# A change to a kernel

A Trainium2 kernel in raw Bass. Each change is traced through the code before it is run; then its result is given, and at the end why.

## The inputs

From the reference program:

~~~python
D_MODEL = 1024
BATCH = 1
SEQ = 512
DEPTH = 2
N_MEM = 256
EPS = 1e-6
POOL_WINDOWS = (2, 4, 8, 16)
POOL_MAX_W = max(POOL_WINDOWS)
POOL_GROUPS = len(POOL_WINDOWS)
POOL_WIDTH = D_MODEL // 2
POOL_GROUP_DIM = POOL_WIDTH // POOL_GROUPS
SGU_WIDTH = D_MODEL // 2
SGU_GROUPS = 4
SGU_GROUP_DIM = SGU_WIDTH // SGU_GROUPS
SGU_CHUNK = 128
EVEN_IN = POOL_WIDTH + 2 * SGU_WIDTH
DIL_HEADS = 8
DIL_HEAD_DIM = 64
DIL_WIDTH = DIL_HEADS * DIL_HEAD_DIM
DIL_PAIRS = ((128, 1), (512, 4), (2048, 16))
DIL_BLOCK = 128
ROPE_THETA = 500000.0
ROPE_DIM = DIL_HEAD_DIM // 4
RET_HEADS = 4
RET_HEAD_DIM = 128
RET_WIDTH = RET_HEADS * RET_HEAD_DIM
RET_CHUNK = 128
RET_THETA = 10000.0
ODD_SIZES = (DIL_WIDTH, DIL_WIDTH, DIL_WIDTH, RET_WIDTH, RET_WIDTH, RET_WIDTH, RET_WIDTH)
ODD_IN = sum(ODD_SIZES)
XATTN_HEADS = 4
XATTN_HEAD_DIM = D_MODEL // XATTN_HEADS
D_FF = -(-8 * D_MODEL // (3 * 256)) * 256
N_EVEN = (DEPTH + 1) // 2
N_ODD = DEPTH // 2
_drawn_inputs = setup_inputs
def setup_inputs(seed: int = 0) -> dict:
    key = jax.random.key(seed)
    ks = iter(jax.random.split(key, 32))
    f32 = jnp.float32
    def normal(shape, fan_in):
        return jax.random.normal(next(ks), shape, f32) * (fan_in ** -0.5)
    def gain(shape):
        return 1.0 + 0.02 * jax.random.normal(next(ks), shape, f32)
    return {
        "x": jax.random.normal(next(ks), (BATCH, SEQ, D_MODEL), f32),
        "mem": jax.random.normal(next(ks), (BATCH, N_MEM, D_MODEL), f32),
        "even_mix_norm": gain((N_EVEN, D_MODEL)),
        "even_w_in": normal((N_EVEN, D_MODEL, EVEN_IN), D_MODEL),
        "pool_w": normal((N_EVEN, POOL_GROUPS, POOL_GROUP_DIM, POOL_GROUP_DIM), POOL_GROUP_DIM),
        "pool_scale": gain((N_EVEN, POOL_WIDTH)),
        "sgu_norm": gain((N_EVEN, SGU_WIDTH)),
        "sgu_w": normal((N_EVEN, SGU_GROUPS, SGU_CHUNK, SGU_CHUNK), SGU_CHUNK),
        "sgu_b": gain((N_EVEN, SGU_GROUPS, SGU_CHUNK)),
        "even_w_out": normal((N_EVEN, POOL_WIDTH + SGU_WIDTH, D_MODEL), POOL_WIDTH + SGU_WIDTH),
        "odd_mix_norm": gain((N_ODD, D_MODEL)),
        "odd_w_in": normal((N_ODD, D_MODEL, ODD_IN), D_MODEL),
        "odd_w_out": normal((N_ODD, DIL_WIDTH + RET_WIDTH, D_MODEL), DIL_WIDTH + RET_WIDTH),
        "xattn_norm": gain((DEPTH, D_MODEL)),
        "mem_norm": gain((DEPTH, D_MODEL)),
        "xattn_wq": normal((DEPTH, D_MODEL, D_MODEL), D_MODEL),
        "xattn_wkv": normal((DEPTH, D_MODEL, 2 * D_MODEL), D_MODEL),
        "xattn_wo": normal((DEPTH, D_MODEL, D_MODEL), D_MODEL),
        "ffn_norm": gain((DEPTH, D_MODEL)),
        "ffn_w_gate_up": normal((DEPTH, D_MODEL, 2 * D_FF), D_MODEL),
        "ffn_w_down": normal((DEPTH, D_FF, D_MODEL), D_FF),
        "final_norm": gain((D_MODEL,)),
    }
def setup_inputs(seed=0):
    import zlib
    import numpy as np
    out = dict(_drawn_inputs(seed))
    spreads = {}
    factors = {'even_mix_norm': 3.057,
     'pool_scale': 4.463,
     'sgu_norm': 8.0,
     'sgu_b': 6.559,
     'odd_mix_norm': 4.555,
     'xattn_norm': 8.0,
     'mem_norm': 8.0,
     'ffn_norm': 3.24,
     'final_norm': 2.754}
    for name, (base, spread) in spreads.items():
        noise = np.random.default_rng([zlib.crc32(name.encode()), seed]).standard_normal(out[name].shape)
        drawn = base * np.exp(spread * noise) if base else spread * noise
        out[name] = __import__('jax').numpy.asarray(drawn.astype(out[name].dtype))
    for name, factor in factors.items():
        out[name] = (out[name] * factor).astype(out[name].dtype)
    return out
~~~

## The kernel

This version passes the check below. Parts that the changes do not touch are left out, as marked.

~~~python
from contextlib import ExitStack
import numpy as np
import concourse.bass as bass
from concourse import mybir
F32 = mybir.dt.float32
F32R = mybir.dt.float32r
ACT = mybir.ActivationFunctionType
ALU = mybir.AluOpType
AX = mybir.AxisListType
P = 128
D = 1024
S = 512
M = 256
KT = D // P
TT = S // P
MT = M // P
# ... lines 17 to 24 left out
PAD = 16
DIL_H, RET_H, X_H = 8, 4, 4
# ... lines 27 to 30 left out
U_KV = 2 * KT
# ... lines 32 to 34 left out
MIX_UNIT = (U_KV, KV_UNIT[1] - U_MIX1)
X_UNIT = (U_KV + U_MIX0, KV_UNIT[1] + U_KV)
# ... lines 37 to 40 left out
A_K, A_XV, A_KV = 0, 8, 12
A_Q, A_XO, A_O, A_X = 0, 8, 16, 24
A_DN, A_F = 2 * FT, 2 * FT + KT
KV_ACC = (0, A_KV + A_MIX0 + A_X + A_F + B_MIX1)
MIX_ACC = (A_KV, KV_ACC[1] - B_MIX1)
X_ACC = (A_KV + A_MIX0, KV_ACC[1] + A_KV)
F_ACC = tuple(a + A_X for a in X_ACC)
C_EVEN, C_ODD, C_XN, C_FN, C_MN, C_PS, C_ALL = 0, 8, 16, 32, 48, 64, 68
X_ORDER = (("xs", 0), ("xs", 1), ("xt", 0), ("xs", 2), ("xt", 1), ("xs", 3), ("xt", 2), ("xt", 3))
def aux_plan():
    who, at = [], {}
    def add(name, s):
        at[name] = len(who)
        who.extend(s)
    add("mem", "vvvv")
    add("mem row", "v")
    add("x", "a" * 8)
    add(("row", 0), "v")
    for layer in range(LAYERS):
        if layer:
            add(("mean", 3), "v")
            add(("row", 3), "v")
            add(("ds", 0), "vvvv")
            add(("ds", 1), "vvvv")
            for h in range(DIL_H):
                add(("dt", h), "aaa")
                if h + 2 < DIL_H:
                    add(("ds", h + 2), "vvvv")
            add(("rs", 0), "vvv")
            order_ret(lambda h: add(("rs", h), "vvv"), lambda h: None, lambda h: add(("rt", h), "v"))
# ... lines 71 to 77 stand in the diff
    add(("mean", 6), "v")
    return who, at
def order_ret(scores, values, turn):
# ... lines 81 to 94 left out
def program(nc, d):
    who, aux_at = aux_plan()
    with ExitStack() as ctx:
        def sem(name):
            return ctx.enter_context(nc.semaphore(name))
        def fixed(name, shape, dt=F32):
            return ctx.enter_context(nc.sbuf_tensor(name, shape, dt))
        base = (nc.sbuf_base + 31) // 32 * 32
        fixed("arena", [P, 120 * 256])
        def at(name, kib, shape, dt=F32):
            return nc.alloc_sbuf_tensor_at(name, shape, dt, offset=int(base + kib * 1024))
        act_hi = at("act_hi", 0, [P, FT, S], F32R)
        act_lo = at("act_lo", 44, [P, FT, S], F32R)
# ... lines 108 to 130 stand in the diff
        cs_r = at("cs_r", 32, [P, 2, S])
        decay012 = at("decay012", 32, [P, 3, S])
        band = at("band", 38, [P, S])
# ... lines 134 to 142 left out
        y_tok = at("y_tok", 88, [P, TT, D])
        hT = fixed("hT", [P, KT, S])
        raw = fixed("raw", [P, RING, UW])
        w_hi = fixed("w_hi", [P, RING, UW], F32R)
        w_lo = fixed("w_lo", [P, RING, UW], F32R)
# ... lines 148 to 153 stand in the diff
        rstd_mrow = fixed("rstd_mrow", [P, M])
        ident = fixed("ident", [P, P])
        ones = fixed("ones", [P, P])
        vecs = fixed("vecs", [P, C_ALL])
        invcnt = fixed("invcnt", [P, 4, PAD])
        mean_w = fixed("mean_w", [P, 1])
        mexp = fixed("mexp", [P, TT])
        ssq = fixed("ssq", [P, TT])
        ssq_m = fixed("ssq_m", [P, MT])
        ssq_v = fixed("ssq_v", [P, TT])
        var_e = fixed("var_e", [P, TT])
        var_m = fixed("var_m", [P, MT])
        var_v = fixed("var_v", [P, TT])
        rstd_tok = fixed("rstd_tok", [P, TT])
        rstd_m = fixed("rstd_m", [P, MT])
# ... lines 169 to 176 left out
        accs = [ctx.enter_context(nc.psum_tensor(f"acc{i}", [P, 512], F32)) for i in range(4)]
        auxs = [ctx.enter_context(nc.psum_tensor(f"aux{i}", [P, 512], F32)) for i in range(4)]
# ... lines 179 to 183 left out
        acc_drained = sem("acc_drained")
        aux_done = sem("aux_done")
        aux_free_v = sem("aux_free_v")
        aux_free_a = sem("aux_free_a")
# ... lines 188 to 195 left out
        x_sq = sem("x_sq")
        sq_ready = sem("sq_ready")
        sq_added = sem("sq_added")
        uhi_ready = sem("uhi_ready")
        u_ready = sem("u_ready")
# ... lines 201 to 206 stand in the diff
        vgelu = sem("vgelu")
        vsq = sem("vsq")
        vn_ready = sem("vn_ready")
# ... lines 210 to 235 left out
        def aux_free(eng, t):
            if t >= 4:
                w = who[t - 4]
                eng.wait_ge(aux_free_v if w == "v" else aux_free_a, who[:t - 3].count(w))
        def slot_free(eng, n, i=None):
            ends, count = used[n]
            eng.wait_ge(acc_done if ends else unit_used, lin(count, i, RING))
        PHX, PHM1 = (8, 24), 16
# ... lines 244 to 249 stand in the diff
            return who[:t + 1].count("a")
        def decay(h):
            return decay012[:, h, :] if h < 3 else sqsum[:, :]
# ... lines 253 to 262 left out
        def kv_used(a):
            rows_used(a + A_K, KT)
            cols_used(a + A_XV, MT)
            cols_used(a + A_XV + MT, MT)
        for layer in range(LAYERS):
            a = MIX_ACC[layer]
            if layer == 0:
                kv_used(KV_ACC[0])
# ... lines 271 to 273 left out
            else:
# ... lines 275 to 282 left out
                kv_used(KV_ACC[1])
            rows_used(X_ACC[layer] + A_Q, KT)
# ... lines 285 to 291 left out
        def _(sp):
            sp.dma_start(mem_tok[:, :, 0:D // 2], mem_rows[:, :, 0:D // 2]).then_inc(mem_in, 16)
# ... lines 294 to 297 left out
            for t in range(TT):
                sp.dma_start(x_tok[:, t, :], d["x"][0, t * P:(t + 1) * P, :]).then_inc(x_in, 16)
            sp.dma_start(sgu_g[:, :], d["sgu_g"]).then_inc(c0_in, 16)
            sp.dma_start(sgu_b[:, :, :], d["sgu_b"].rearrange("p (g t) -> p g t", g=4)).then_inc(c0_in, 16)
            sp.dma_start(ws_t[:, :, :], d["ws_t"]).then_inc(c0_in, 16)
            sp.dma_start(pool_w[:, :, :], d["pool_w"]).then_inc(c0_in, 16)
# ... lines 304 to 314 left out
        def _(act):
            def split(n, i=None):
# ... lines 317 to 322 left out
                act.activation(w_hi[:, s, :], raw[:, s, :], ACT.Copy).then_inc(hi_ready, 1)
            def residual(norm, j, gcol, t):
                act.wait_ge(acc_drained, t + 1)
                dst = sqsum[:, :] if j == 0 else tmp[:, j % 2, :]
                if j >= 3:
                    act.wait_ge(sq_added, 6 * (norm - 1) + j - 2)
                act.activation(dst, hT[:, j, :], ACT.Square).then_inc(sq_ready, 1)
                if gcol is not None:
                    act.activation(u_hi[:, j, :], hT[:, j, :], ACT.Copy, scale=vecs[:, gcol + j:gcol + j + 1])\
                        .then_inc(uhi_ready, 1)
            def mem_hi_part(layer, j):
# ... lines 334 to 339 stand in the diff
            act.dma_start(mem_tok[:, :, D // 2:], mem_rows[:, :, D // 2:]).then_inc(mem_in, 16)
            act.dma_start(vecs[:, :], d["vecs"]).then_inc(mem_in, 16)
# ... lines 342 to 344 left out
            for n in range(1, LEAD):
                split(n)
# ... lines 347 to 368 stand in the diff
            for t in range(TT):
                act.wait_ge(acc_drained, a0 + A_V + t + 1)
                act.activation(vn[:, t, :], vn[:, t, :], ACT.Gelu_apprx_tanh).then_inc(vgelu, 1)
                act.wait_ge(vgelu, t + 1)
                if t == 0:
                    act.wait_ge(x_sq, TT + MT)
                else:
                    act.wait_ge(vsq, t)
                act.activation(junk[:, 0:S], vn[:, t, :], ACT.Square, accum_out=ssq_v[:, t:t + 1]).then_inc(vsq, 1)
                split(u0 + t + 4 + LEAD)
            for g in range(4):
                split(u0 + g + 8 + LEAD)
                act.wait_ge(acc_drained, a0 + A_U + g + 1)
                act.activation(uu[:, g, :], uu[:, g, :], ACT.Gelu_apprx_tanh).then_inc(ugelu, 1)
            for g in range(4):
                act.wait_ge(acc_done, a0 + A_POOL + g + 1)
                y_hi_part(g, accs[(a0 + A_POOL + g) % 4][:, :], scale=vecs[:, C_PS + g:C_PS + g + 1])
            for g in range(4):
                act.wait_ge(y_full, g + 1)
                y_hi_part(4 + g, tmp[:, g % 2, :])
# ... lines 389 to 395 left out
            def cross_attention(layer):
                a0, u0 = X_ACC[layer], X_UNIT[layer]
                def exps(h):
                    for q in range(TT):
                        act.wait_ge(max_ready, XMAX[layer] + 2 * h + q // 2 + 1)
                        t = aux_at["xs", layer, h] + q // 2
                        ins = act.activation(xp[:, h % 2, q, :], auxs[t % 4][:, (q % 2) * M:(q % 2 + 1) * M], ACT.Exp,
                                             bias=nmax[:, h % 2, q:q + 1], accum_out=psums[:, h % 2, q:q + 1])
                        if q % 2:
                            ins.then_inc(aux_free_a, 1)
                def turned(h):
# ... lines 407 to 424 stand in the diff
                turned(2)
                parts(1)
                turned(3)
                parts(2)
                parts(3)
                out_phase(layer, 3 * layer + 2, u0 + KT, a0 + A_O, C_FN + 8 * layer)
            def ffn(layer):
# ... lines 432 to 435 left out
                def group(g, i=None):
                    for e in range(2):
# ... lines 438 to 442 left out
                        if g or e:
                            idx = pair - 1 if i is None else i * 2 + (pair - 1)
                            act.activation(act_hi[:, idx, :], tmp[:, 2 + (pair - 1) % 2, :], ACT.Copy).then_inc(ahi_ready, 1)
                        if not g and not e:
                            split(n + 1 + LEAD)
                        act.wait_ge(acc_drained, lin(a0 + 2 * pair + 1, i, 4))
                        act.activation(tmp[:, e, :], tmp[:, e, :], ACT.Silu).then_inc(silu_ready, 1)
# ... lines 450 to 456 left out
                act.activation(act_hi[:, FT - 1, :], tmp[:, 3, :], ACT.Copy).then_inc(ahi_ready, 1)
# ... lines 458 to 462 left out
            def odd_mixer():
# ... lines 464 to 468 left out
                def partners(r, t, far):
                    act.wait_ge(acc_drained, t + 1)
# ... lines 471 to 483 left out
                def turned(h):
                    for e, (o, w) in enumerate(((0, 512), (512, 512), (1024, 256))):
                        t = aux_at["dt", h] + e
                        act.wait_ge(aux_done, t + 1)
                        act.activation(dpt[:, o:o + w], auxs[t % 4][:, 0:w], ACT.Copy).then_inc(aux_free_a, 1)
                def side(place):
# ... lines 490 to 493 left out
                    else:
                        act.wait_ge(acc_drained, a0 + B_D + c + 1)
# ... lines 496 to 505 left out
                for h in range(DIL_H):
                    turned(h)
                    first, second = side_units(h)
                    side(first)
                    if h % 2:
                        t = a0 + B_D + 2 * h
                        act.wait_ge(acc_done, t + 1)
                        y_hi_part(h // 2, accs[t % 4][:, :])
# ... lines 514 to 521 left out
                for h in range(RET_H):
                    act.wait_ge(aux_free_v, freed_v(aux_at["rt", h]))
                    y_hi_part(4 + h, tmp[:, 2 + h % 2, :])
            out_phase(0, 1, MIX_UNIT[0] + U_OUT0, MIX_ACC[0] + A_OUT0, C_XN)
            cross_attention(0)
            ffn(0)
            odd_mixer()
# ... lines 529 to 534 stand in the diff
            act.wait_ge(rstd_ready, ROUND[6] + 1)
            for t in range(1, TT, 2):
                act.activation(y_tok[:, t, :], y_tok[:, t, :], ACT.Copy, scale=rstd_tok[:, t:t + 1])\
                    .then_inc(out_ready_a, 1)
        @block.gpsimd
        def _(pool):
            pool.memset(ones[:, :], 1.0).then_inc(const_set, 1)
            pool.memset(mean_w[:, :], 1.0 / D).then_inc(const_set, 1)
            pool.memset(mexp[:, :], -0.5).then_inc(const_set, 1)
            pool.memset(a_pad[:, :, 0:PAD], 0.0).then_inc(const_set, 1)
# ... lines 545 to 547 left out
            def norm_power(norm):
                pool.wait_ge(aux_free_v, freed_v(aux_at["mean", norm]))
                power(rstd_tok[:, :], var_e[:, :], TT)
            def add_squares(norm):
                for j in range(1, KT - 1):
# ... lines 553 to 556 left out
                    pool.tensor_tensor(sqsum[:, :], sqsum[:, :], tmp[:, j % 2, :], ALU.add).then_inc(sq_added, 1)
            pool.wait_ge(var_ready, 1)
            power(rstd_m[:, :], var_m[:, :], MT)
# ... lines 560 to 562 left out
            pool.affine_select(out=ws_t[:, :, :], in_=ws_t[:, :, :], compare_op=ALU.is_ge, fill=0.0, base=0,
                               pattern=[[0, 4], [1, P]], channel_multiplier=-1).then_inc(ws_masked, 1)
            steps = 0
            for g, win in enumerate(WINDOWS):
                pool.wait_ge(acc_drained, MIX_ACC[0] + A_A + g + 1)
# ... lines 568 to 589 left out
            for layer in range(LAYERS):
                if layer:
                    add_squares(3)
                    norm_power(3)
                    for r in range(16):
                        dst = (tq_d if r < 4 else tk_d)[:, r % 4, :] if r < 8 else tq[:, r - 8, :]
                        pool.wait_ge(rot_half, r + 1)
                        pool.tensor_tensor(dst, dst, tmp[:, 2 + r % 2, :], ALU.add).then_inc(rot_ready, 1)
# ... lines 598 to 607 left out
        def _(dve):
# ... lines 609 to 620 left out
            def acc(t):
                return accs[t % 4]
# ... lines 623 to 635 left out
            def mean_to_var(norm):
                t = aux_at["mean", norm]
                dve.wait_ge(aux_done, t + 1)
                dve.tensor_scalar(var_e[:, :], auxs[t % 4][:, 0:TT], EPS, None, ALU.add).then_inc(aux_free_v, 1)
# ... lines 640 to 645 left out
            def make_row(norm):
                t = aux_at["row", norm]
                dve.wait_ge(aux_done, t + 1)
                dve.tensor_copy(rstd_row[:, :], auxs[t % 4][:, :]).then_inc(aux_free_v, 1)
                dve.wait_ge(aux_free_v, freed_v(t))
            def scaled(t, dst, sems=None, f=None):
# ... lines 652 to 654 left out
                else:
                    ins = dve.scalar_tensor_tensor(out=dst, in0=acc(t)[:, :], scalar=f, in1=rstd_row[:, :],
                                                   op0=ALU.mult, op1=ALU.mult)
                ins.then_inc(acc_drained, 1)
            def scaled_tok(t, dst, i):
                dve.wait_ge(acc_done, t + 1)
                dve.tensor_scalar(dst, acc(t)[:, :], rstd_tok[:, i:i + 1], None, ALU.mult).then_inc(acc_drained, 1)
            def mem_lo_part(layer, j):
                c = C_MN + 8 * layer + j
                dve.wait_ge(mhi_ready, 8 * layer + j + 1)
                dve.scalar_tensor_tensor(out=mem_lo[:, j, :], in0=memT[:, j, :], scalar=vecs[:, c:c + 1],
                                         in1=mem_hi[:, j, :].bitcast(F32), op0=ALU.mult, op1=ALU.subtract)\
                    .then_inc(mlo_ready, 1)
            def out_tile(j):
                k = aux_at["out"] + j
                if j == 0:
                    dve.wait_ge(fin_in, 16)
                w = slice(j * P, (j + 1) * P)
                dve.wait_ge(aux_done, k + 1)
                dve.tensor_tensor(y_tok[:, :, w], auxs[k % 4][:, :].rearrange("p (t f) -> p t f", t=TT),
                                  fin_g[:, w].rearrange("p (a f) -> p a f", a=1).broadcast_to([P, TT, P]),
                                  ALU.mult).then_inc(aux_free_v, 1)
            def residual_phase(layer, norm, a0, u0, per, gcol, with_mem=False):
                for j in range(KT):
# ... lines 679 to 681 left out
                    dve.tensor_tensor(hT[:, j, :], hT[:, j, :], acc(a0 + j)[:, :], ALU.add).then_inc(acc_drained, 1)
# ... lines 683 to 689 left out
                if gcol is not None:
                    u_lo_part(norm, KT - 1, gcol)
            def kv_drain(layer, j):
# ... lines 693 to 704 stand in the diff
                dve.tensor_copy(memT[:, 2 * t:2 * t + 2, :], auxs[k % 4][:, :].rearrange("p (a b) -> p a b", a=2))\
                    .then_inc(aux_free_v, 1)
                if t == 0:
                    split(0)
            dve.wait_ge(aux_free_v, freed_v(aux_at["mem"] + 3))
# ... lines 710 to 713 left out
            dve.wait_ge(x_sq, MT)
            dve.tensor_scalar(var_m[:, :], ssq_m[:, :], 1.0 / D, EPS, ALU.mult, ALU.add).then_inc(var_ready, 1)
            for j in range(KT):
                split(j + LEAD)
                if j == 0:
                    dve.wait_ge(rstd_ready, 1)
                    for t in range(MT):
                        ins = dve.tensor_scalar(diag[:, t * P:(t + 1) * P], ident[:, :], rstd_m[:, t:t + 1], None,
                                                ALU.mult)
                    ins.then_inc(diag_ready, 1)
                if j == 1:
                    t = aux_at["mem row"]
                    dve.wait_ge(aux_done, t + 1)
                    dve.tensor_copy(rstd_mrow[:, :], auxs[t % 4][:, 0:M]).then_inc(aux_free_v, 1)
                    dve.wait_ge(aux_free_v, freed_v(t))
# ... lines 729 to 734 stand in the diff
                        .then_inc(var_ready, 1)
# ... lines 736 to 747 stand in the diff
                if n == 0:
                    make_row(0)
            for t in range(TT):
                scaled_tok(a0 + A_V + t, vn[:, t, :], t)
            def pooled(g):
                win = WINDOWS[g]
                dve.wait_ge(win_ready, g + 1)
                n1 = step(dve.tensor_tensor(tmp[:, 2, 0:PAD], wsum[:, 2, PAD:2 * PAD], invcnt[:, g, :], ALU.mult))
                dve.scalar_tensor_tensor(out=a_pad[:, g, 2 * PAD:PAD + S], in0=wsum[:, 2, 2 * PAD:PAD + S], scalar=1.0 / win,
                                         in1=a_pad[:, g, 2 * PAD:PAD + S], op0=ALU.mult, op1=ALU.subtract)
                dve.wait_ge(dve_step, n1)
                dve.tensor_tensor(a_pad[:, g, PAD:2 * PAD], tmp[:, 2, 0:PAD], a_pad[:, g, PAD:2 * PAD], ALU.subtract)\
# ... lines 760 to 762 left out
            for g in range(4):
                split(u0 + 4 + g + LEAD)
                scaled(a0 + A_A + g, a_pad[:, g, PAD:PAD + S])
                if g == 0:
                    dve.wait_ge(vsq, TT)
                    dve.tensor_scalar(var_v[:, :], ssq_v[:, :], 1.0 / S, EPS, ALU.mult, ALU.add)\
                        .then_inc(var_ready, 1)
                if g == 1:
                    dve.wait_ge(rstd_ready, 3)
                    for t in range(TT):
                        dve.scalar_tensor_tensor(out=vn[:, t, :], in0=vn[:, t, :], scalar=rstd_v[:, t:t + 1],
                                                 in1=sgu_g[:, :], op0=ALU.mult, op1=ALU.mult).then_inc(vn_ready, 1)
# ... lines 775 to 778 left out
            for g in range(4):
                t = a0 + A_POOL + g
                y_lo_part(g, acc(t)[:, :], g + 1, acc_drained, scale=vecs[:, C_PS + g:C_PS + g + 1])
            for g in range(4):
# ... lines 783 to 786 left out
                dve.tensor_tensor(tmp[:, g % 2, :].rearrange("p (n t) -> p n t", n=TT),
                                  acc(t)[:, :].rearrange("p (n t) -> p n t", n=TT),
                                  sgu_b[:, g:g + 1, :].broadcast_to([P, TT, P]), ALU.add).then_inc(acc_drained, 1)
                dve.wait_ge(acc_drained, t + 1)
                dve.wait_ge(ugelu, g + 1)
                dve.tensor_tensor(tmp[:, g % 2, :], tmp[:, g % 2, :], uu[:, g, :], ALU.mult).then_inc(y_full, 1)
                if g:
                    y_lo_part(4 + g - 1, tmp[:, (g - 1) % 2, :], 4 + g, y_ready)
            y_lo_part(7, tmp[:, 1, :], 8, y_ready)
            residual_phase(0, 1, a0 + A_OUT0, u0 + U_OUT0, 1, C_XN)
            def cross_attention(layer):
                norm = 3 * layer + 1
                a0, u0 = X_ACC[layer], X_UNIT[layer]
                if layer:
# ... lines 801 to 806 stand in the diff
                        if j == 4:
# ... lines 808 to 816 stand in the diff
                        dve.wait_ge(aux_done, t + 1)
                        dve.tensor_reduce(nmax[:, h % 2, 2 * q:2 * q + 2],
                                          auxs[t % 4][:, :].rearrange("p (a b) -> p a b", a=2), AX.X, ALU.max,
                                          negate=True).then_inc(max_ready, 1)
                def normalise(h):
                    dve.wait_ge(aux_free_a, freed_a(aux_at["xs", layer, h] + 1))
                    n = step(dve.reciprocal(pinv[:, h % 2, :], psums[:, h % 2, :]))
                    dve.wait_ge(dve_step, n)
                    for q in range(TT):
                        ins = dve.tensor_scalar(xp[:, h % 2, q, :], xp[:, h % 2, q, :], pinv[:, h % 2, q:q + 1],
                                                None, ALU.mult)
                    ins.then_inc(p_ready, 1)
                def parts(h):
                    for e in range(2):
# ... lines 831 to 836 stand in the diff
                        mean_to_var(norm)
                        make_diag(norm)
                        split(u0 + 1 + LEAD)
# ... lines 840 to 853 stand in the diff
                u0, a0 = F_UNIT[layer], F_ACC[layer]
                pr0 = layer * FT
                def lo_of(pair, i=None):
                    dve.wait_ge(ahi_ready, lin(pr0 + pair + 1, i, 2))
                    idx = pair if i is None else i * 2 + pair
                    dve.tensor_tensor(act_lo[:, idx, :], tmp[:, 2 + pair % 2, :], act_hi[:, idx, :].bitcast(F32),
                                      ALU.subtract).then_inc(act_ready, 1)
                def group(g, i=None):
                    for e in range(2):
# ... lines 863 to 872 left out
                        dve.tensor_tensor(tmp[:, e, :], acc(tg)[:, :], rstd_row[:, :], ALU.mult)\
                            .then_inc(acc_drained, 1)
# ... lines 875 to 879 left out
                        dve.tensor_tensor(tmp[:, 2 + e, :], acc(tg + 1)[:, :], rstd_row[:, :], ALU.mult)\
                            .then_inc(acc_drained, 1)
                        dve.wait_ge(silu_ready, lin(SILU[layer] + pair + 1, i, 2))
                        dve.wait_ge(acc_drained, lin(tg + 2, i, 4))
                        dve.tensor_tensor(tmp[:, 2 + e, :], tmp[:, 2 + e, :], tmp[:, e, :], ALU.mult)\
# ... lines 885 to 891 left out
            def odd_mixer():
# ... lines 893 to 900 left out
                def masked(h):
                    for i in range(TT):
# ... lines 903 to 905 left out
                        dve.scalar_tensor_tensor(out=dp[:, h % 2, o:o + w], in0=auxs[t % 4][:, 0:w],
                                                 scalar=float(DH) ** -0.5, in1=band[:, S - w:S], op0=ALU.mult,
                                                 op1=ALU.add).then_inc(aux_free_v, 1)
                    for i in range(TT):
                        t = aux_at["ds", h] + i
                        o, w = ROWS[i]
                        dve.wait_ge(aux_free_v, freed_v(t))
# ... lines 913 to 923 left out
                def decayed(h):
                    for e, kts in enumerate(((0,), (1, 3), (2,))):
# ... lines 926 to 932 left out
                        ins.then_inc(aux_free_v, 1)
# ... lines 934 to 971 left out
                for h in range(DIL_H):
# ... lines 973 to 978 left out
                    if h % 2:
                        t = a0 + B_D + 2 * h
                        y_lo_part(h // 2, acc(t)[:, :], PHM1 + h // 2 + 1, acc_drained)
# ... lines 982 to 986 left out
                def head_norm(h):
# ... lines 988 to 995 left out
                    dve.tensor_scalar(rvar[:, h % 2, :], mv[:, :, 1], EPS, None, ALU.add).then_inc(rvar_ready, 1)
# ... lines 997 to 1000 left out
                    ins.then_inc(acc_drained, 1)
                def gated(h):
# ... lines 1003 to 1005 left out
                    dve.tensor_tensor(tmp[:, 2 + h % 2, :], auxs[t % 4][:, :], gate[:, h, :], ALU.mult)\
                        .then_inc(aux_free_v, 1)
# ... lines 1008 to 1025 left out
            dve.wait_ge(aux_free_v, freed_v(aux_at["mean", 6]))
# ... lines 1027 to 1030 left out
        def _(pe):
            def three(out, w_h, w_l, x_h, x_l, first, last):
                pe.matmul(out, w_h, x_h, start=first, stop=False)
                pe.matmul(out, w_h, x_l, start=False, stop=False)
                return pe.matmul(out, w_l, x_h, start=False, stop=last)
            def acc_free(t, i=None):
                if t >= 4:
                    pe.wait_ge(acc_drained, lin(t - 3, i, 4))
# ... lines 1039 to 1053 left out
            def cols_units(n0, t0, x_h, x_l, tiles, before=None, after=None):
                for q in range(4):
# ... lines 1056 to 1058 left out
                    for kk in range(2):
# ... lines 1060 to 1063 left out
                        for m in range(tiles):
                            if k == 0:
                                acc_free(t0 + m)
                            tok = slice(m * P, (m + 1) * P)
# ... lines 1068 to 1077 left out
            def mean(norm):
# ... lines 1079 to 1082 left out
                for i in range(TT):
                    out, tok = auxs[t % 4][:, i:i + 1], slice(i * P, (i + 1) * P)
# ... lines 1085 to 1087 left out
            def row(norm):
# ... lines 1089 to 1091 left out
                pe.matmul(auxs[t % 4][:, :], ones[:, :], diag, start=True, stop=True).then_inc(aux_done, 1)
# ... lines 1093 to 1156 left out
            for g in range(4):
                t = a0 + A_SGU + g
                acc_free(t)
                for n in range(TT):
                    ins = pe.matmul(accs[t % 4][:, n * P:(n + 1) * P], vn[:, n, g * P:(g + 1) * P], ws_t[:, g, :],
                                    start=True, stop=True)
                ins.then_inc(acc_done, 1)
            def out_unit(u0, t0, j, k0, k1, before=None):
# ... lines 1165 to 1169 left out
                for k in range(k0, k1):
                    if before is not None:
                        before(k)
                    w = slice(k * P, (k + 1) * P)
                    ins = three(accs[t % 4][:, :], w_hi[:, s, w], w_lo[:, s, w], y_hi[:, k, :], y_lo[:, k, :],
# ... lines 1175 to 1184 left out
            for j in range(3):
                out_unit(u0 + U_OUT0, a0 + A_OUT0, j, 0, KT // 2,
                         before=(lambda k: pe.wait_ge(acc_drained, a0 + A_POOL + k + 1)) if j == 0 else None)
            out_proj(u0 + U_OUT0, a0 + A_OUT0, lambda k: pe.wait_ge(y_ready, k - 3))
            def cross_attention(layer):
                norm = 3 * layer + 1
                a0, u0 = X_ACC[layer], X_UNIT[layer]
# ... lines 1192 to 1207 stand in the diff
                    for k in range(MT):
                        t = aux_at["xt", layer, h] + k
                        aux_free(pe, t)
                        for i in range(TT):
                            ins = pe.transpose(auxs[t % 4][:, i * P:(i + 1) * P], xp[:, h % 2, i, k * P:(k + 1) * P],
# ... lines 1213 to 1230 stand in the diff
                        turn(0)
                turn(1)
                scores(3)
# ... lines 1234 to 1239 left out
                for j in range(KT):
                    rows_unit(u0 + KT + j, a0 + A_O + j, y_hi, y_lo,
                              before=(lambda k: pe.wait_ge(acc_drained, a0 + A_XO + k + 1)) if j == 0 else None)
            def turn_out(j):
                k = aux_at["out"] + j
                aux_free(pe, k)
                pe.wait_ge(acc_drained, F_ACC[1] + A_DN + j + 1)
                for t in range(TT):
                    ins = pe.transpose(auxs[k % 4][:, t * P:(t + 1) * P], hT[:, j, t * P:(t + 1) * P], ident[:, :])
# ... lines 1249 to 1269 left out
            def odd_mixer():
# ... lines 1271 to 1283 left out
                def turn(h):
                    pe.wait_ge(p_ready, X_H + h + 1)
# ... lines 1286 to 1295 left out
                def values(h):
# ... lines 1297 to 1300 left out
                    pe.wait_ge(aux_free_a, freed_a(aux_at["dt", h] + 2))
# ... lines 1302 to 1333 left out
                def ret_values(h):
                    t = a0 + B_R + h
                    acc_free(t)
                    pe.wait_ge(aux_free_v, freed_v(aux_at["rs", h] + 2))
# ... lines 1338 to 1343 left out
                def ret_turn(h):
                    t = aux_at["rt", h]
                    aux_free(pe, t)
                    pe.wait_ge(acc_drained, a0 + B_R + h + 1)
# ... lines 1348 to 1412 left out
    for layer in range(LAYERS):
# ... lines 1414 to 1461 left out
~~~

## The check

Each version is built for the chip and then run in the instruction-level simulator with its race detector on. The run must end, and the outputs must be finite and agree with the reference within bounds. A version can fail by a data race, a semaphore race, a deadlock, NaN or inf, wrong values, a read of memory that it has not written, or a refusal by the build. The simulator fills memory that was never written with NaN and refuses most reads of bytes that still belong to an earlier tile.

## Change 1, to the kernel above

~~~diff
--- before.py
+++ after.py
@@ -71,7 +71,7 @@
         add(("mean", 3 * layer + 1), "v")
         add(("row", 3 * layer + 1), "v")
         for name, h in X_ORDER:
-            add((name, layer, h), "aa")
+            add((name, layer, h), "aa" if name == "xs" else "vv")
         add(("mean", 3 * layer + 2), "v")
         add(("row", 3 * layer + 2), "v")
     add("out", "v" * 8)
@@ -108,23 +108,27 @@
         y_hi = at("y_hi", 0, [P, KT, S], F32R)
         y_lo = at("y_lo", 16, [P, KT, S], F32R)
         x_tok = at("x_tok", 0, [P, TT, D])
-        mem_tok = at("mem_tok", 16, [P, MT, D])
+        mem_tok = at("mem_tok", 56, [P, MT, D])
+        wsum = at("wsum", 8, [P, 3, PAD + S])
+        a_pad = at("a_pad", 23.75, [P, 4, PAD + S])
         vn = at("vn", 32, [P, TT, S])
         uu = at("uu", 40, [P, 4, S])
-        a_pad = at("a_pad", 64, [P, 4, PAD + S])
-        wsum = at("wsum", 8, [P, 3, PAD + S])
-        ws_t = at("ws_t", 72.5, [P, 4, P])
-        pool_w = at("pool_w", 74.5, [P, 4, P])
-        sgu_b = at("sgu_b", 76.5, [P, 4, P])
-        sgu_g = at("sgu_g", 78.5, [P, S])
-        junk = at("junk", 84, [P, D])
+        ws_t = at("ws_t", 80, [P, 4, P])
+        pool_w = at("pool_w", 82, [P, 4, P])
+        sgu_b = at("sgu_b", 84, [P, 4, P])
+        sgu_g = at("sgu_g", 86, [P, S])
         mem_hi = at("mem_hi", 32, [P, KT, M], F32R)
         mem_lo = at("mem_lo", 40, [P, KT, M], F32R)
-        xk = at("xk", 48, [P, KT, M])
-        xv = at("xv", 56, [P, MT, D])
-        xq = at("xq", 64, [P, KT, S])
+        xq = at("xq", 16, [P, KT, S])
+        xk = at("xk", 56, [P, KT, M])
+        xk_hi = at("xk_hi", 48, [P, KT, M], F32R)
+        xk_lo = at("xk_lo", 56, [P, KT, M], F32R)
+        xv = at("xv", 72, [P, MT, D])
+        xv_hi = at("xv_hi", 64, [P, MT, D], F32R)
+        xv_lo = at("xv_lo", 72, [P, MT, D], F32R)
         xp = at("xp", 80, [P, 2, TT, M])
-        xpt = at("xpt", 32, [P, 2, MT, S])
+        xpt_hi = at("xpt_hi", 32, [P, 2, MT, S], F32R)
+        xpt_lo = at("xpt_lo", 40, [P, 2, MT, S], F32R)
         tq_d = at("tq_d", 8, [P, 4, S])
         tk_d = at("tk_d", 24, [P, 4, S])
         gate = at("gate", 8, [P, 4, S])
@@ -148,6 +152,7 @@
         memT = fixed("memT", [P, KT, M])
         tmp = fixed("tmp", [P, 4, S])
         diag = tmp[:, 3, :]
+        junk = tmp[:, 0:2, :].rearrange("p a b -> p (a b)")
         fin_g = memT[:, 0:KT // 2, :].rearrange("p a b -> p (a b)")
         sqsum = fixed("sqsum", [P, S])
         rstd_row = fixed("rstd_row", [P, S])
@@ -201,6 +206,11 @@
         var_ready = sem("var_ready")
         rstd_ready = sem("rstd_ready")
         diag_ready = sem("diag_ready")
+        kvhi_ready = sem("kvhi_ready")
+        kvlo_ready = sem("kvlo_ready")
+        qhi_ready = sem("qhi_ready")
+        qlo_ready = sem("qlo_ready")
+        pthi_ready = sem("pthi_ready")
         mhi_ready = sem("mhi_ready")
         mlo_ready = sem("mlo_ready")
         part_hi = sem("part_hi")
@@ -244,6 +254,13 @@
         XMAX, DMAX = (0, 2 * X_H + TT * DIL_H), 2 * X_H
         SILU = (0, FT + RET_H)
         ROUND = {0: 1, 1: 3, 2: 4, 3: 5, 4: 6, 5: 7, 6: 8}
+        def kv_split_due(n):
+            return {**{j + 1: (j,) for j in range(KT)}, 12: (8, 9), 16: (10, 11)}.get(n, ())
+        def kv_tile(j, k, v):
+            if j < KT:
+                return k[:, j, :]
+            c, m = (j - KT) // MT, (j - KT) % MT
+            return v[:, m, c * S:(c + 1) * S]
         def freed_v(t):
             return who[:t + 1].count("v")
         def freed_a(t):
@@ -334,6 +351,10 @@
                 act.wait_ge(aux_free_v, freed_v(aux_at["mem"] + j // 2))
                 act.activation(mem_hi[:, j, :], memT[:, j, :], ACT.Copy,
                                scale=vecs[:, C_MN + 8 * layer + j:C_MN + 8 * layer + j + 1]).then_inc(mhi_ready, 1)
+            def kv_hi_parts(layer, n):
+                for j in kv_split_due(n):
+                    act.wait_ge(acc_drained, KV_ACC[layer] + j + 1)
+                    act.activation(kv_tile(j, xk_hi, xv_hi), kv_tile(j, xk, xv), ACT.Copy).then_inc(kvhi_ready, 1)
             def y_hi_part(j, src, scale=1.0):
                 act.activation(y_hi[:, j, :], src, ACT.Copy, scale=scale).then_inc(part_hi, 1)
             act.dma_start(ident[:, :], d["ident"]).then_inc(mem_in, 16)
@@ -347,22 +368,25 @@
             for t in range(MT):
                 if t:
                     act.wait_ge(x_sq, t)
-                act.activation(junk[:, :], mem_tok[:, t, :], ACT.Square, accum_out=ssq_m[:, t:t + 1]).then_inc(x_sq, 1)
+                act.activation(junk, mem_tok[:, t, :], ACT.Square, accum_out=ssq_m[:, t:t + 1]).then_inc(x_sq, 1)
             for j in range(KT):
                 split(j + LEAD)
+                kv_hi_parts(0, j)
                 if 2 <= j < 2 + TT:
                     act.wait_ge(x_in, 16 * TT)
                     act.wait_ge(x_sq, MT + j - 2)
-                    act.activation(junk[:, :], x_tok[:, j - 2, :], ACT.Square, accum_out=ssq[:, j - 2:j - 1])\
+                    act.activation(junk, x_tok[:, j - 2, :], ACT.Square, accum_out=ssq[:, j - 2:j - 1])\
                         .then_inc(x_sq, 1)
             for j in range(KT):
                 split(KT + j + LEAD)
+                kv_hi_parts(0, KT + j)
                 t = aux_at["x"] + j
                 act.wait_ge(aux_done, t + 1)
                 act.activation(hT[:, j, :], auxs[t % 4][:, :], ACT.Copy).then_inc(aux_free_a, 1)
                 act.wait_ge(aux_free_a, freed_a(t))
                 act.activation(u_hi[:, j, :], hT[:, j, :], ACT.Copy, scale=vecs[:, C_EVEN + j:C_EVEN + j + 1])\
                     .then_inc(uhi_ready, 1)
+            kv_hi_parts(0, U_KV)
             a0, u0 = MIX_ACC[0], MIX_UNIT[0]
             for n in range(4):
                 split(u0 + n + LEAD)
@@ -407,18 +431,26 @@
                     for k in range(MT):
                         t = aux_at["xt", layer, h] + k
                         act.wait_ge(aux_done, t + 1)
-                        act.activation(xpt[:, h % 2, k, :], auxs[t % 4][:, :], ACT.Copy).then_inc(aux_free_a, 1)
+                        act.activation(xpt_hi[:, h % 2, k, :], auxs[t % 4][:, :], ACT.Copy).then_inc(pthi_ready, 1)
                 def parts(h):
                     for e in range(2):
                         t = a0 + A_XO + 2 * h + e
                         act.wait_ge(acc_done, t + 1)
                         y_hi_part(2 * h + e, accs[t % 4][:, :])
+                def q_hi_part(j):
+                    act.wait_ge(acc_drained, a0 + A_Q + j + 1)
+                    act.activation(y_hi[:, j, :], xq[:, j, :], ACT.Copy).then_inc(qhi_ready, 1)
                 for j in range(KT):
+                    if j >= 2:
+                        q_hi_part(j - 1)
                     split(u0 + j + LEAD)
+                    if j == 1:
+                        q_hi_part(0)
                     if j == 6:
                         turned(0)
                     elif j >= 3 and j % 2:
                         exps(j // 2 - 1)
+                q_hi_part(KT - 1)
                 turned(1)
                 exps(3)
                 parts(0)
@@ -529,6 +561,8 @@
             out_phase(1, 4, MIX_UNIT[1] + U_OUT1, MIX_ACC[1] + B_OUT1, C_XN + 8, with_mem=True)
             for n in range(U_KV):
                 split(KV_UNIT[1] + n + LEAD)
+                kv_hi_parts(1, n)
+            kv_hi_parts(1, U_KV)
             cross_attention(1)
             ffn(1)
             act.wait_ge(aux_free_v, freed_v(aux_at["mean", 6]))
@@ -693,12 +727,16 @@
                 t = KV_ACC[layer] + j
                 dve.wait_ge(acc_done, t + 1)
                 if j < KT:
-                    ins = dve.tensor_tensor(xk[:, j, :], acc(t)[:, 0:M], rstd_mrow[:, :], ALU.mult)
+                    ins = dve.tensor_tensor(kv_tile(j, xk, xv), acc(t)[:, 0:M], rstd_mrow[:, :], ALU.mult)
                 else:
-                    c, m = (j - KT) // MT, (j - KT) % MT
-                    ins = dve.tensor_scalar(xv[:, m, c * S:(c + 1) * S], acc(t)[:, :], rstd_m[:, m:m + 1], None,
-                                            ALU.mult)
+                    m = (j - KT) % MT
+                    ins = dve.tensor_scalar(kv_tile(j, xk, xv), acc(t)[:, :], rstd_m[:, m:m + 1], None, ALU.mult)
                 ins.then_inc(acc_drained, 1)
+            def kv_lo_parts(layer, n):
+                for j in kv_split_due(n):
+                    dve.wait_ge(kvhi_ready, A_KV * layer + j + 1)
+                    dve.tensor_tensor(kv_tile(j, xk_lo, xv_lo), kv_tile(j, xk, xv),
+                                      kv_tile(j, xk_hi, xv_hi).bitcast(F32), ALU.subtract).then_inc(kvlo_ready, 1)
             for t in range(4):
                 k = aux_at["mem"] + t
                 dve.wait_ge(aux_done, k + 1)
@@ -729,6 +767,7 @@
                     kv_drain(0, 0)
                 if j:
                     kv_drain(0, j)
+                kv_lo_parts(0, j)
                 if j == 6:
                     dve.wait_ge(x_sq, MT + TT)
                     dve.tensor_scalar(var_e[:, 0:TT], ssq[:, 0:TT], 1.0 / D, EPS, ALU.mult, ALU.add)\
@@ -736,12 +775,14 @@
                     make_diag(0)
             for j in range(KT):
                 split(KT + j + LEAD)
+                kv_lo_parts(0, KT + j)
                 if j:
                     u_lo_part(0, j - 1, C_EVEN)
                 if j % 4 == 3:
                     for m in range(MT):
                         kv_drain(0, KT + (j // 4) * MT + m)
             u_lo_part(0, KT - 1, C_EVEN)
+            kv_lo_parts(0, U_KV)
             a0, u0 = MIX_ACC[0], MIX_UNIT[0]
             for n in range(4):
                 split(u0 + n + LEAD)
@@ -801,6 +842,7 @@
                     for j in range(KT):
                         split(KV_UNIT[1] + j + LEAD)
                         kv_drain(1, j)
+                        kv_lo_parts(1, j)
                         if j == 2:
                             mean_to_var(norm)
                             make_diag(norm)
@@ -808,9 +850,21 @@
                             make_row(norm)
                     for j in range(KT):
                         split(KV_UNIT[1] + KT + j + LEAD)
+                        kv_lo_parts(1, KT + j)
                         if j % 4 == 3:
                             for m in range(MT):
                                 kv_drain(1, KT + (j // 4) * MT + m)
+                    kv_lo_parts(1, U_KV)
+                def q_lo_part(j):
+                    dve.wait_ge(qhi_ready, KT * layer + j + 1)
+                    dve.tensor_tensor(y_lo[:, j, :], xq[:, j, :], y_hi[:, j, :].bitcast(F32), ALU.subtract)\
+                        .then_inc(qlo_ready, 1)
+                def turned(h):
+                    for k in range(MT):
+                        t = aux_at["xt", layer, h] + k
+                        dve.wait_ge(pthi_ready, MT * (X_H * layer + h) + k + 1)
+                        dve.tensor_tensor(xpt_lo[:, h % 2, k, :], auxs[t % 4][:, :],
+                                          xpt_hi[:, h % 2, k, :].bitcast(F32), ALU.subtract).then_inc(aux_free_v, 1)
                 def maxima(h):
                     for q in range(2):
                         t = aux_at["xs", layer, h] + q
@@ -831,6 +885,8 @@
                         t = a0 + A_XO + 2 * h + e
                         y_lo_part(2 * h + e, acc(t)[:, :], PHX[layer] + 2 * h + e + 1, acc_drained)
                 for j in range(KT):
+                    if j:
+                        q_lo_part(j - 1)
                     if j != 1 or layer:
                         split(u0 + j + LEAD)
                     if j == 0 and not layer:
@@ -840,14 +896,21 @@
                         make_row(norm)
                     if j >= 3 and j % 2:
                         maxima(j // 2 - 1)
+                    if j == 6:
+                        turned(0)
                     scaled(a0 + A_Q + j, xq[:, j, :], f=float(256) ** -0.5)
                     if j >= 3 and j % 2:
                         normalise(j // 2 - 1)
+                q_lo_part(KT - 1)
+                turned(1)
                 maxima(3)
                 parts(0)
                 normalise(3)
-                for h in range(1, X_H):
-                    parts(h)
+                turned(2)
+                parts(1)
+                turned(3)
+                parts(2)
+                parts(3)
                 residual_phase(layer, 3 * layer + 2, a0 + A_O, u0 + KT, 1, C_FN + 8 * layer)
             def ffn(layer):
                 norm = 3 * layer + 2
@@ -1192,16 +1255,16 @@
                 if layer:
                     kv_proj(1, after=stats_after(norm, 2, 4))
                 def scores(h):
-                    pe.wait_ge(acc_drained, a0 + A_Q + 2 * h + 2)
+                    pe.wait_ge(qlo_ready, KT * layer + 2 * h + 2)
                     for c in range(2):
                         t = aux_at["xs", layer, h] + c
                         aux_free(pe, t)
                         for e in range(2):
                             i = 2 * c + e
                             for k in range(2):
-                                ins = pe.matmul(auxs[t % 4][:, e * M:(e + 1) * M],
-                                                xq[:, 2 * h + k, i * P:(i + 1) * P], xk[:, 2 * h + k, :],
-                                                start=(k == 0), stop=(k == 1))
+                                f, tok = 2 * h + k, slice(i * P, (i + 1) * P)
+                                ins = three(auxs[t % 4][:, e * M:(e + 1) * M], y_hi[:, f, tok], y_lo[:, f, tok],
+                                            xk_hi[:, f, :], xk_lo[:, f, :], k == 0, k == 1)
                         ins.then_inc(aux_done, 1)
                 def turn(h):
                     pe.wait_ge(p_ready, (X_H + DIL_H) * layer + h + 1)
@@ -1213,18 +1276,21 @@
                                                ident[:, :])
                         ins.then_inc(aux_done, 1)
                 def values(h):
-                    pe.wait_ge(aux_free_a, freed_a(aux_at["xt", layer, h] + 1))
+                    pe.wait_ge(aux_free_v, freed_v(aux_at["xt", layer, h] + 1))
                     for e in range(2):
                         t = a0 + A_XO + 2 * h + e
                         acc_free(t)
                         for k in range(MT):
-                            ins = pe.matmul(accs[t % 4][:, :], xv[:, k, (2 * h + e) * P:(2 * h + e + 1) * P],
-                                            xpt[:, h % 2, k, :], start=(k == 0), stop=(k == MT - 1))
+                            w = slice((2 * h + e) * P, (2 * h + e + 1) * P)
+                            ins = three(accs[t % 4][:, :], xv_hi[:, k, w], xv_lo[:, k, w],
+                                        xpt_hi[:, h % 2, k, :], xpt_lo[:, h % 2, k, :], k == 0, k == MT - 1)
                         ins.then_inc(acc_done, 1)
                 for j in range(KT):
                     rows_unit(u0 + j, a0 + A_Q + j, u_hi, u_lo, before=u_in(norm) if j == 0 else None)
                     if not layer:
                         stats_after(norm)(j)
+                    if j == 2:
+                        pe.wait_ge(kvlo_ready, A_KV * (layer + 1))
                     if j in (2, 4, 6):
                         scores(j // 2 - 1)
                     if j == 5:
~~~

### Trace

1. Hunks in order.
 - aux_plan: the "xt" tiles become "vv".
 - Arena: mem_tok 56, a_pad 23.75, ws_t/pool_w/sgu_b/sgu_g 80 to 88, xq 16, xk 56, new xk_hi 48, xk_lo 56, xv 72, xv_hi 64, xv_lo 72, xpt_hi 32, xpt_lo 40.
 - junk becomes tmp[:, 0:2].
 - Five new semaphores; helpers `kv_split_due` and `kv_tile`.
 - ACT: kv_hi_parts, q_hi_part, and turned writing xpt_hi.
 - DVE: kv_lo_parts, q_lo_part, turned, reordered parts.
 - PE: scores and values use `three`; new waits on qlo_ready, kvlo_ready, aux_free_v.

2. Arena in KiB.
 - y_hi 0-16, y_lo 16-32, xq 16-32.
 - a_pad is 4*528*4 = 8448 B, so 23.75-32; wsum 8-14.19.
 - vn/mem_hi/xpt_hi 32-40; uu/mem_lo/xpt_lo 40-48.
 - xk_hi 48-56; xk, xk_lo and mem_tok 56-64; xv_hi 64-72; xv and xv_lo 72-80; xp 2*4*256*4 = 8 KiB at 80-88.
 - The arena size is unchanged, so space does not grow.

3. Does xk overwrite mem_tok too early? DVE passes `dve.wait_ge(x_sq, MT)` and all four mem aux_done waits before kv_drain(0, 0). The ACT squares and the PE transposes, mem_tok's visible readers, have ended. Closed.

4. Does a_pad clash? At the start x_tok ends at 16, so the pad memset is alone. y_lo[3] (22-24) covers the first 0.25 KiB of a_pad[0]. y_lo_part(3) needs part_hi 4, which ACT raises after acc_done of pool tile 3. The Trainium skill's tensor engine page says matmuls start and end in program order, so pool tile 0 has been read. y_lo[4..7] come later. Closed.

5. Do the sgu constants meet xp? xp is first written by exps(0) behind max_ready, behind layer 0 scores, after the mixer's PE and DVE readers. During KV the new xk_hi..xv range ends at 80, so they are apart.

6. junk in tmp[0:2]: mem and x squares chain on x_sq; DVE at this time uses diag = tmp[3]. The vn squares use tmp[0], chained by `act.wait_ge(vsq, t)`, the first by x_sq = 6. DVE's SGU write of tmp[g % 2] follows its `dve.wait_ge(vsq, TT)`. `junk[:, 0:S]` slices a 2-D view as fin_g does. Pool's window lines are left out.

7. KV splitting counts. kv_split_due gives n=1..8 tiles 0..7, 12 gives (8, 9), 16 gives (10, 11): twelve in order.
 - First trip: ACT n=1 splits unit 1+LEAD, then waits acc_drained 1; DVE at j=1 performs that split, drains 0 and 1, then waits kvhi 1.
 - Middle, n=12: tiles 8, 9 were drained at DVE n=11, and ACT n=12 waits acc_drained 10.
 - Last: n=16 tiles 10, 11 after DVE's n=15 drains.
 - Layer 1 uses kvhi 12+j+1, and ACT puts its split first in each trip. No cycle shows; RING, LEAD and the PE x-transpose placement are left out.

8. In-place xk_lo over xk: ACT's read ends at kvhi_ready, and ACT waited on acc_drained, so DVE's own earlier write is covered too. PE waits `kvlo_ready, A_KV * (layer + 1)` = 12 then 24 before any score or value. One PSUM-free tensor_tensor, legal.

9. xq over y_lo: scaled(Q j) waits acc_done of that Q tile, after every out-projection read of y_lo on PE. q_hi_part(j) waits acc_drained, q_lo_part waits `KT * layer + j + 1`, scores(h) waits KT*layer+2h+2, which covers f = 2h, 2h+1. h=3 in layer 1 gives 16, the final qlo count. Closed.

10. Deadlock in the Q loop?
 - Layer 0, j=0: DVE splits u0+1+LEAD before scaled(0). ACT's j=1 does that split before q_hi_part(0), so neither waits on the other.
 - j=4: q_hi_part(3) needs scaled(3), which DVE does before normalise(0); exps(0) precedes on ACT at j=3, needing only maxima(0).
 - j=6: ACT q_hi(5), split, turned(0); DVE q_lo(5), split, turned(0), scaled(6). PE issued turn(0) at j=5 with p_ready from DVE's j=3; nothing circular.
 - End: ACT q_hi(7), turned(1), exps(3), parts(0), turned(2), parts(1); DVE q_lo(7), turned(1), maxima(3), parts(0), normalise(3), turned(2), parts(1). normalise(3) needs only exps(3).

11. Aux banks. Relative tiles: xs0 0-1, xs1 2-3, xt0 4-5, xs2 6-7, xt1 8-9, xs3 10-11, xt2 12-13, xt3 14-15.
 - xt1 waits xt0 by v, from DVE turned(0). xs3 waits xs2 by a; xt2 waits xt1 by v; xt3 waits xs3 by a.
 - DVE's v increments run stats, xt0..xt3, mean: plan order. ACT's a increments from exps likewise.
 - Do ACT and DVE read one bank together, which the Trainium skill's PSUM page calls a collision even for two reads? DVE waits pthi `MT * (X_H * layer + h) + k + 1`, raised when ACT's copy ends; k=0,h=0 gives 1, k=1,h=3,layer 1 gives 16. Closed, and aux_free_v implies both reads ended.

12. xpt slot reuse: xpt_hi[0] is rewritten by turned(2) after ACT's parts(0) saw acc_done for both values(0) tiles; xpt_lo[0] follows through pthi. The PE lines fixing turn(2) and values(1) are left out; the old ACT order turned(2), parts(1), turned(3) matches DVE's new order.

13. y_hi/y_lo reused by parts(h): writes f = 2h, 2h+1 after acc_done of values(h), behind scores(h) on PE. scores(3) reads 6, 7 only. part_hi is not shared with qhi_ready, so PHX holds.

14. PE operands: all F32R, K=128, score output 256 columns within one bank half. start on the second half clears bits after the first half's group has closed; data stays. Operand order matches the removed matmuls, and lo terms keep precision like the projections.

15. Weighing: no fault was followed to a failure. The riskiest access is DVE's second read of the xt banks and of xpt_hi; `dve.wait_ge(pthi_ready, ...)` closes it. The q split cycle is closed by the j=1 ordering on ACT. Left-out PE order is the remaining doubt. The forecast is a pass.

Verdict before the run: it passes the check (chance of passing: 83 in 100).

### Result

The version passed the check.

## Why change 1 passed

A near version deadlocked:

~~~text
DeadlockException: Deadlock detected!
simulate(): machine quiescent with 9 timeline(s) still parked — deadlock:
  Core 0: DVE waits for ACT, ACT waits for DVE.
  The program has branches, so an instruction said to be still to come may never run.
  Core 0: DVE is stuck at I-2114 (TensorTensor, kernel.py:651): hi_ready (Sem104) is 40 and must be >= 41. ACT I-448 (Activation, kernel.py:340) would add 1, but comes 2 instructions after I-445, where ACT is stuck; 151 more instructions would add to it.
[cut]
~~~

From that version to this one:

~~~diff
--- before.py
+++ after.py
@@ -442,7 +442,9 @@
                     act.activation(y_hi[:, j, :], xq[:, j, :], ACT.Copy).then_inc(qhi_ready, 1)
                 for j in range(KT):
-                    if j:
+                    if j >= 2:
                         q_hi_part(j - 1)
                     split(u0 + j + LEAD)
+                    if j == 1:
+                        q_hi_part(0)
                     if j == 6:
                         turned(0)
~~~

The place nearest to breaking is the start of the cross-attention query loop in layer 0. There DVE runs `if j != 1 or layer:` before its `split(u0 + j + LEAD)`, and at j = 0 it splits one unit ahead, so DVE needs ACT's high half of unit u0+1+LEAD before it reaches `scaled(a0 + A_Q + j, xq[:, j, :], ...)` for j = 0. That drain is what `q_hi_part(0)` waits for through `act.wait_ge(acc_drained, a0 + A_Q + j + 1)`.

In the passing version ACT at j = 1 runs `split(u0 + j + LEAD)` first and `if j == 1: q_hi_part(0)` after it, so `hi_ready` rises before ACT waits for DVE.

The near version called `q_hi_part(j - 1)` ahead of the split already at j = 1. Its run shows the cycle: DVE is stuck at a TensorTensor with `hi_ready` at 40, needing 41; the ACT Activation that would add 1 comes 2 instructions after the one where ACT is stuck. The part of the message shown does not say what I-445 is. The two versions differ only in where `q_hi_part(0)` stands at j = 1, and moving it behind the split ends the deadlock, so ACT is stuck in `q_hi_part(0)`. The Trainium skill's PSUM page says that the ScalarE and VectorE queues are strict FIFO, so a wait must not precede, on its own queue, the increment its producer needs.

The trace in hindsight. Step 10 decided it: it took j = 0 and j = 1 of layer 0, saw DVE's early split of u0+1+LEAD, and found that ACT does that split before `q_hi_part(0)`.

No step of the trace is found false.

Step 6 left Pool's window lines open, step 7 the PE transpose placement and the ring constants, and step 12 rested on left-out PE lines for turn(2) and values(1). The pass settles those doubts for the simulator. It settles nothing about the chip, which is not run.

To carry over. When a change adds a wait on one engine for another engine's drain, check the trip where the other engine runs ahead, here the early weight split at j = 0, and confirm that the increment it needs is issued before the new wait.
